# A change to a kernel

A Trainium2 kernel in Tile. Each change is traced through the code before it is run; then its result is given, and at the end why.

## The inputs

From the reference program:

~~~python
D_MODEL = 1024
BATCH = 1
SEQ = 256
DEPTH = 2
N_MIXERS = 2
BLOCK_Q = 128
DA_HEADS = 8
DA_HEAD_DIM = 64
SB_HEADS = 16
SB_HEAD_DIM = 64
REL_BUCKETS = 32
REL_MAX_DIST = 128
MOE_GROUPS = 4
MOE_EXPERTS_PER_GROUP = 8
MOE_TOP_K = 2
MOE_HIDDEN = 512
N_EXPERTS = MOE_GROUPS * MOE_EXPERTS_PER_GROUP
DEEPNORM_ALPHA = (2 * DEPTH) ** 0.25
DEEPNORM_BETA = (8 * DEPTH) ** -0.25
LN_EPS = 1e-5
RMS_EPS = 1e-6
NEG_INF = -1e30
N_DA_LAYERS = (DEPTH + 1) // 2
N_SB_LAYERS = DEPTH // 2
kernel_name = "hybrid_diffattn_stickbreak_hmoe_deepnorm"
~~~

The reference program's inputs, by name, type and shape:

~~~text
x: float32 [1, 256, 1024]
rel_table: float32 [32, 8]
da_wq: float32 [1, 1024, 1024]
da_wk: float32 [1, 1024, 1024]
da_wv: float32 [1, 1024, 1024]
da_wo: float32 [1, 1024, 1024]
da_lq1: float32 [1, 64]
da_lk1: float32 [1, 64]
da_lq2: float32 [1, 64]
da_lk2: float32 [1, 64]
da_subln_g: float32 [1, 128]
sb_wq: float32 [1, 1024, 1024]
sb_wk: float32 [1, 1024, 1024]
sb_wv: float32 [1, 1024, 1024]
sb_wo: float32 [1, 1024, 1024]
ln_mix_g: float32 [2, 1024]
ln_mix_b: float32 [2, 1024]
ln_ffn_g: float32 [2, 1024]
ln_ffn_b: float32 [2, 1024]
moe_w_group: float32 [2, 1024, 4]
moe_b_group: float32 [2, 4]
moe_w_expert: float32 [2, 1024, 32]
moe_b_expert: float32 [2, 32]
moe_w1: float32 [2, 32, 1024, 512]
moe_w3: float32 [2, 32, 1024, 512]
moe_w2: float32 [2, 32, 512, 1024]
~~~

## The kernel

This version passes the check below. Parts that the changes do not touch are left out, as marked.

~~~python
import math
from contextlib import ExitStack
import concourse.bass as bass
import concourse.tile as tile
from concourse import mybir
from concourse._compat import with_exitstack
F32 = mybir.dt.float32
F32R = mybir.dt.float32r
BF = mybir.dt.bfloat16
I32 = mybir.dt.int32
AF = mybir.ActivationFunctionType
OP = mybir.AluOpType
AX = mybir.AxisListType
ET = mybir.EngineType
P = 128
D = 1024
S = 256
NT = S // P
KC = D // P
DEPTH = 2
N_EXP = 32
N_GRP = 4
EPG = 8
HID = 512
BUCKETS = 32
MAX_DIST = 128
ALPHA = (2 * DEPTH) ** 0.25
LAM_INIT = 0.8 - 0.6 * math.exp(0.0)
NEG = -1e30
CAP = 64
GRP = 256 // CAP
VEC = 384
RING = 14
SPLIT = 5
@with_exitstack
def trunk(ctx: ExitStack, tc: tile.TileContext, a, out, dbg=None):
    nc = tc.nc
    ctx.enter_context(tc.manual_schedule())
    cp = ctx.enter_context(tc.tile_pool(name="cp", bufs=1))
    pS = ctx.enter_context(tc.tile_pool(name="pS", bufs=2, space=bass.MemoryType.PSUM))
    pA = ctx.enter_context(tc.tile_pool(name="pA", bufs=2, space=bass.MemoryType.PSUM))
    pY = ctx.enter_context(tc.tile_pool(name="pY", bufs=2, space=bass.MemoryType.PSUM))
    dr = ctx.enter_context(tc.tile_pool(name="dr", bufs=1, space=bass.MemoryType.DRAM))
    rg = ctx.enter_context(tc.tile_pool(name="rg", bufs=RING))
    sp = ctx.enter_context(tc.tile_pool(name="sp", bufs=1))
    sm = ctx.enter_context(tc.tile_pool(name="sm", bufs=2))
    def bankS():
        return pS.tile([P, 2, 512], F32, name="bS")
    def bankA():
        return pA.tile([P, 512], F32, name="bA")
    def bankY():
        return pY.tile([P, 512], F32, name="bY")
    stream = []
    def add_cols(w, h, i):
        v = w.rearrange("(k p) n -> p k n", p=P)
        stream.append((v[:, 4 * i:4 * i + 4, h * 512:(h + 1) * 512], 4, 512))
# ... lines 57 to 75 left out
    def issue():
        n = state["issued"]
        if n == len(stream):
            return
        src, g, w = stream[n]
        t = rg.tile([P, 2048], F32, name="w").rearrange("p (g w) -> p g w", g=g)
        nc.sync.dma_start(t, src)
        ring[n] = t
        state["issued"] = n + 1
    def take(n):
        n0 = state["used"]
        state["used"] = n0 + n
        return [ring.pop(n0 + i) for i in range(n)]
    def refill(n):
        for _ in range(n):
            issue()
    tab = cp.tile([BUCKETS, 8], F32, name="tab")
    nc.sync.dma_start(tab, a["rel_table"])
    pool0 = ExitStack()
    ph0 = pool0.enter_context(tc.tile_pool(name="at0", bufs=1))
    oneh = ph0.tile([P, VEC], F32, name="aT", bufs=3)[0:BUCKETS]
    nc.sync.dma_start(oneh, a["c_bucket"])
    x = cp.tile([P, NT, D], F32, name="x")
# ... lines 99 to 102 left out
    jp = cp.tile([P, P], F32, name="jp")
    nc.gpsimd.iota(jp, pattern=[[1, P]], base=0, channel_multiplier=-1, allow_small_or_imprecise_dtypes=True)
    ident = cp.tile([P, P], F32, name="ident")
    nc.vector.tensor_scalar(ident, jp, 0.0, None, op0=OP.is_equal)
    identb = cp.tile([P, P], BF, name="identb")
    nc.vector.tensor_scalar(identb, jp, 0.0, None, op0=OP.is_equal)
    upb = cp.tile([P, P], BF, name="upb")
    nc.vector.tensor_scalar(upb, jp, 0.0, None, op0=OP.is_gt)
    oneb = cp.tile([P, P], BF, name="oneb")
    nc.vector.memset(oneb, 1.0)
    negu = cp.tile([P, P], F32, name="negu")
    nc.vector.tensor_scalar(negu, jp, 0.0, -1.0, op0=OP.is_le, op1=OP.mult)
    negone = cp.tile([P, P], F32, name="negone")
    nc.vector.memset(negone, -1.0)
    maskb = cp.tile([P, P], BF, name="maskb")
    nc.vector.tensor_scalar(maskb, jp, 0.0, NEG, op0=OP.is_le, op1=OP.mult)
    scaled = cp.tile([P, P], F32, name="scaled")
    nc.vector.tensor_scalar(scaled, ident, ALPHA, None, op0=OP.mult)
    io = cp.tile([P, 256], F32, name="io")
    nc.gpsimd.iota(io, pattern=[[1, 256]], base=1, channel_multiplier=0, allow_small_or_imprecise_dtypes=True)
    order = cp.tile([P, N_EXP], F32, name="order")
    nc.gpsimd.iota(order, pattern=[[-1, N_EXP]], base=N_EXP, channel_multiplier=0, allow_small_or_imprecise_dtypes=True)
    flip = cp.tile([P, P], F32, name="flip")
    nc.gpsimd.iota(flip, pattern=[[1, P]], base=-(P - 1), channel_multiplier=1, allow_small_or_imprecise_dtypes=True)
    nc.vector.tensor_scalar(flip, flip, 0.0, None, op0=OP.is_equal)
    mhalf = cp.tile([P, 16], F32, name="mhalf")
    nc.vector.memset(mhalf, -0.5)
    wr = cp.tile([P, KC, 36], F32, name="wr")
    rb = cp.tile([P, 36], F32, name="rb")
    gcs = [cp.tile([P, 2, KC], F32, name=f"gc{i}") for i in range(DEPTH)]
    fold = cp.tile([P, 72], F32, name="fold")
    def row(ap, n):
        return bass.AP(tensor=ap.tensor, offset=ap.offset, ap=[[0, P], [1, n]])
    def load_layer(layer):
        nc.sync.dma_start(wr[:, :, 0:4], a["moe_w_group"][layer].rearrange("(k p) n -> p k n", p=P))
        nc.sync.dma_start(wr[:, :, 4:36], a["moe_w_expert"][layer].rearrange("(k p) n -> p k n", p=P))
        nc.sync.dma_start(rb[:, 0:4], row(a["moe_b_group"][layer], 4))
        nc.sync.dma_start(rb[:, 4:36], row(a["moe_b_expert"][layer], 32))
        for i, nm in enumerate(("ln_mix_g", "ln_mix_b")):
            nc.sync.dma_start(gcs[layer][:, i, :], a[nm][layer].rearrange("(k p) -> p k", p=P))
    def fold_router(tmp, gc):
        wb = tmp[:, 0:288].rearrange("p (k n) -> p k n", k=KC)
        sums = tmp[:, 288:360]
        nc.vector.tensor_tensor(wb, wr, gc[:, 1, :, None].to_broadcast([P, KC, 36]), op=OP.mult)
        nc.vector.reduce_sum(sums[:, 36:72], wb.rearrange("p k n -> p n k"), axis=AX.X)
        nc.vector.tensor_tensor(wr, wr, gc[:, 0, :, None].to_broadcast([P, KC, 36]), op=OP.mult)
        nc.vector.reduce_sum(sums[:, 0:36], wr.rearrange("p k n -> p n k"), axis=AX.X)
        return sums
    def fold_done(sums):
        ps = bankY()
        nc.tensor.matmul(ps[:, 0:72], negone, sums, start=True, stop=True)
        nc.vector.tensor_copy(fold[:, 0:36], ps[:, 0:36])
        nc.vector.tensor_tensor(fold[:, 36:72], rb, ps[:, 36:72], op=OP.subtract)
    def ln_stats(st, t, h, src):
        nc.vector.bn_stats(st[t][:, h, :], src)
    def ln_tiles():
        return [sm.tile([P, 2, 6], F32, name=f"st{t}") for t in range(NT)]
    def ln_scale(st, t):
        mv = sm.tile([P, 2], F32, name="mv")
        rs = sm.tile([P, 1], F32, name="rs")
        nc.vector.bn_aggr(mv, st[t])
        nc.vector.tensor_scalar(rs, mv[:, 1:2], 1e-5, None, op0=OP.add)
        nc.gpsimd.tensor_tensor(rs, rs, mhalf[:, 0:1], op=OP.pow)
        return mv, rs
    def ln_apply(t, h, src, mv, rs, gt):
        c = slice(h * 512, (h + 1) * 512)
        z = x[:, t, c]
        nc.vector.scalar_tensor_tensor(z, src, mv[:, 0:1], gt[0][h], op0=OP.subtract, op1=OP.mult)
        nc.vector.scalar_tensor_tensor(z, z, rs, gt[1][h], op0=OP.mult, op1=OP.add)
    def halves(t):
        return [x[:, t, 0:512], x[:, t, 512:D]]
    def transpose_x(k, put):
        for t in range(NT):
            ps = bankY()
            for kk in range(4):
                nc.tensor.transpose(ps[:, kk * P:(kk + 1) * P], x[:, t, (k + kk) * P:(k + kk + 1) * P], ident)
            put(t, k, ps.rearrange("p (k n) -> p k n", k=4))
    def split(dh, dl, src, hi=nc.scalar.copy, lo=nc.vector):
        hi(dh, src)
        lo.tensor_tensor(dl, src, dh.bitcast(F32), op=OP.subtract)
    def split_next(hold, engines=None):
        n = hold["n"]
        if n == 64:
            return
        hold["n"] = n + 1
        k = n % 4
        if k == 0:
            hold["w"], = take(1)
        wh = sp.tile([P, 512], F32R, name="wh", bufs=SPLIT)
        wl = sp.tile([P, 512], F32R, name="wl", bufs=SPLIT)
        split(wh, wl, hold["w"][:, k, :],
              *(engines or hold["engines"][n % 2]))
        if k == 3:
            refill(1)
        hold["ready"].append((wh, wl))
    def new_hold(layer):
        even = (nc.vector.tensor_copy if layer else nc.scalar.copy, nc.vector)
        return {"n": 0, "ready": [], "engines": (even, (nc.vector.tensor_copy, nc.gpsimd))}
    def attention(layer, ph, ln_ffn):
        xh = sp.tile([P, KC, S], F32R, name="xh")
        xl = sp.tile([P, KC, S], F32R, name="xl")
        nc.scalar.preload_act_table_set("natural_log_exp_and_others")
        def put_x(t, k, ps):
            split(xh[:, k:k + 4, t * P:(t + 1) * P], xl[:, k:k + 4, t * P:(t + 1) * P], ps)
# ... lines 207 to 211 left out
        def put_o(c, ps, scale=None):
            i = c // 4
            if c % 4 == 0:
                oh[i] = (ph, sp)[i].tile([P, 4, S], F32R, name=("oh", "xh")[i])
                ol[i] = (ph, sp)[i].tile([P, 4, S], F32R, name=("ol", "xl")[i])
            dh, dl = oh[i][:, c % 4, :], ol[i][:, c % 4, :]
            if scale is None:
                split(dh, dl, ps)
            else:
                nc.scalar.activation(dh, ps, AF.Copy, scale=scale)
                nc.vector.scalar_tensor_tensor(dl, ps, scale, dh.bitcast(F32), op0=OP.mult, op1=OP.subtract)
        def proj_T(ps, k, wh, wl):
            for cb in range(4):
                o = ps[cb // 2][:, (cb % 2) * 256:(cb % 2) * 256 + 256]
                cs = slice(cb * P, (cb + 1) * P)
                nc.tensor.matmul(o, wh[:, cs], xh[:, k, :], start=k == 0 and cb % 2 == 0, stop=False,
                                 skip_group_check=True)
                nc.tensor.matmul(o, wh[:, cs], xl[:, k, :], start=False, stop=False, skip_group_check=True)
                nc.tensor.matmul(o, wl[:, cs], xh[:, k, :], start=False, stop=k == KC - 1, skip_group_check=True)
        def proj_N(ps, sh, sl, k, c, wh, wl, ts=range(NT)):
            for t in ts:
                tok = slice(t * P, (t + 1) * P)
                nc.tensor.matmul(ps[t], sh[:, c, tok], wh, start=k == 0, stop=False)
                nc.tensor.matmul(ps[t], sh[:, c, tok], wl, start=False, stop=False)
                nc.tensor.matmul(ps[t], sl[:, c, tok], wh, start=False, stop=k == KC - 1)
        run = (diff_heads if layer == 0 else stick_heads)(ph, put_o)
        side = run.plan
        if layer:
            ln_ffn()
            transpose_x(0, put_x)
        else:
            transpose_x(0, put_x)
            transpose_x(4, put_x)
        while hold["n"] < SPLIT - 1:
            split_next(hold)
        acc = {}
        for u in range(32):
            for f, *args in run.early.get(u, []):
                f(*args)
            if u < 24:
                kind, q = divmod(u, 4)
                if q == 0:
                    ps = [bankA(), bankA()]
                if u == 1 and layer:
                    transpose_x(4, put_x)
                kind %= 3
                for kk in range(2):
                    split_next(hold)
                    k = 2 * q + kk
                    if kind < 2:
                        proj_T(ps, k, *hold["ready"].pop(0))
                    else:
                        proj_N(ps, xh, xl, k, k, *hold["ready"].pop(0))
                if q == 3:
                    if kind < 2:
                        d = ph.tile([P, 4, S], F32, name="qk"[kind] + "T")
                        for b in range(2):
# ... lines 269 to 272 left out
                            elif kind == 0:
                                nc.scalar.mul(dv, sv, 0.125)
                            else:
                                (nc.scalar.copy if b else nc.vector.tensor_copy)(dv, sv)
                        (run.q, run.k)[kind].append(d)
                    else:
                        v = ph.tile([P, NT, 512], F32, name="v")
                        nc.vector.tensor_copy(v[:, 0, :], ps[0])
                        nc.scalar.copy(v[:, 1, :], ps[1])
                        run.v.append(v)
            else:
                i, r = divmod(u - 24, 4)
                h, q = divmod(r, 2)
                if i == 0 and q == 0:
                    if h == 0:
                        acc[h] = [bankA(), bankA()]
                    else:
                        b2 = bankS()
                        acc[h] = [b2[:, 0], b2[:, 1]]
                for kk in range(2):
                    split_next(hold)
                    c = 2 * q + kk
                    if u < 30:
                        proj_N(acc[h], oh[i], ol[i], 4 * i + c, c, *hold["ready"].pop(0))
                if u == 31:
                    for t in range(NT):
                        for c in range(4):
                            proj_N(acc[h], oh[i], ol[i], 4 + c, c, *hold["ready"][c], ts=[t])
            for f, *args in side.get(u, []):
                f(*args)
            if u == 26:
                wb = ph.tile([P, VEC] if layer == 0 else [P, 2, VEC], F32, name="at" if layer == 0 else "l", bufs=2)
                wb = wb if layer == 0 else wb[:, 0]
                sums = fold_router(wb, gcs[layer])
            if u == 28:
                fold_done(sums)
            if u in (29, 31):
# ... lines 310 to 313 left out
                for t in range(NT):
                    z = halves(t)[h]
                    nc.vector.scalar_tensor_tensor(z, z, ALPHA, acc[h][t], op0=OP.mult, op1=OP.add)
                    ln_stats(st, t, h, z)
                    if h:
                        sc.append(ln_scale(st, t))
        xT = [ph.tile([P, 4, S], F32, name=nm) for nm in ("kT", "v")]
        lp = bankY()
        for t in range(NT):
            ts = slice(t * P, (t + 1) * P)
            for i in range(2):
                ps = bankA()
                for kk in range(4):
                    nc.tensor.transpose(ps[:, kk * P:(kk + 1) * P], x[:, t, (4 * i + kk) * P:(4 * i + kk + 1) * P], ident)
                nc.scalar.copy(xT[i][:, :, ts], ps.rearrange("p (k n) -> p k n", k=4))
            for k in range(KC):
                nc.tensor.matmul(lp[:, t * 36:(t + 1) * 36], xT[k // 4][:, k % 4, ts], wr[:, k, :],
                                 start=k == 0, stop=k == KC - 1)
        xh = sp.tile([P, NT, D], F32R, name="xh")
        xl = sp.tile([P, NT, D], F32R, name="xl")
        for t in range(NT):
            mv, rs = sc[t]
            nc.vector.tensor_scalar(x[:, t, :], x[:, t, :], mv[:, 0:1], rs, op0=OP.subtract, op1=OP.mult)
            split(xh[:, t, :], xl[:, t, :], x[:, t, :], nc.scalar.copy, nc.gpsimd)
        return sc, lp, xh, xl
    class Heads:
        def __init__(self):
            self.q, self.k, self.v = [], [], []
            self.early = {}
    def diff_heads(ph, put_o):
        R = Heads()
        lq = ph.tile([P, VEC], F32, name="aT", bufs=3)[:, 0:256].rearrange("p (i n) -> p i n", i=4)
        for i, nm in enumerate(("da_lq1", "da_lk1", "da_lq2", "da_lk2")):
            nc.sync.dma_start(lq[:, i, :], row(a[nm], 64))
        sg = ph.tile([P, 1], F32, name="sg")
        nc.sync.dma_start(sg, a["da_subln_g"].rearrange("o p -> p o"))
        ps = bankY()
        nc.tensor.matmul(ps[0:8, 0:VEC], tab, oneh, start=True, stop=True)
        vec = ph.tile([P, VEC], F32, name="at", bufs=2)[0:8]
        nc.vector.tensor_copy(vec, ps[0:8, 0:VEC])
        nc.vector.memset(vec[:, S:], NEG)
        scr = dr.tile([8, VEC], F32, name="scr")
        nc.sync.dma_start(scr, vec)
        btr = []
        for i in range(2):
            br = ph.tile([P, 4, S], F32, name=("oh", "ol")[i])
# ... lines 360 to 364 left out
        nlam = ph.tile([P, 1], F32, name="nlam")
        def prepare():
            pr = ph.tile([P, VEC], F32, name="at", bufs=2)[:, 0:128].rearrange("p (i n) -> p i n", i=2)
            nc.vector.tensor_tensor(pr, lq[:, 0:4:2, :], lq[:, 1:4:2, :], op=OP.mult)
            ls = ph.tile([P, 2], F32, name="ls")
            nc.vector.reduce_sum(ls, pr, axis=AX.X)
            nc.scalar.activation(ls, ls, AF.Exp)
            nc.vector.tensor_tensor(nlam, ls[:, 1:2], ls[:, 0:1], op=OP.subtract)
            nc.vector.tensor_scalar(nlam, nlam, -LAM_INIT, None, op0=OP.add)
            nc.vector.tensor_scalar(sg, sg, 1.0 - LAM_INIT, None, op0=OP.mult)
        def bias(i):
            if i % 2 == 0:
                R.bt = ph.tile([P, 4, S], F32, name="bt")
            ps = bankY()
            nc.tensor.matmul(ps, flip, btr[i // 2][:, 2 * (i % 2):2 * (i % 2) + 2, :].rearrange("p h n -> p (h n)"),
                             start=True, stop=True)
            nc.scalar.copy(R.bt[:, 2 * (i % 2):2 * (i % 2) + 2, :], ps.rearrange("p (h n) -> p h n", h=2))
        cols = (slice(0, 128), slice(128, 384))
        bcol = (slice(128, 256), slice(0, 256))
        held = {}
        def s1(h):
            sc = bankS()
            qT, kT = R.q[h // 4], R.k[h // 4]
            for t in range(NT):
                for c in range(2):
                    pr_ = slice(c * 64, c * 64 + 64)
                    nc.tensor.matmul(sc[:, c, cols[t]], qT[pr_, h % 4, t * P:(t + 1) * P],
                                     kT[pr_, h % 4, 0:(t + 1) * P], start=True, stop=True, tile_position=(c * 64, 0))
            p = ph.tile([P, 2, VEC], F32, name="f3", bufs=2)
            mx = sm.tile([P, 2, NT], F32, name="mx")
            ss = sm.tile([P, 2, NT], F32, name="ss")
# ... lines 396 to 401 left out
        def s1e(h):
            p, mx, ss = held[h]
            for c in range(2):
                for t in range(NT):
                    nc.scalar.activation(p[:, c, cols[t]], p[:, c, cols[t]], AF.Exp, bias=mx[:, c, t:t + 1],
                                         accum_out=ss[:, c, t:t + 1])
            held[h] = p, ss
        def s2(h):
            p, ss = held.pop(h)
            ri = sm.tile([P, 2, NT], F32, name="ri", bufs=6)
            cf = sm.tile([P, NT], F32, name="cf")
            nc.vector.reciprocal(ri, ss)
            nc.vector.scalar_tensor_tensor(cf, ss[:, 0, :], nlam, ri[:, 1, :], op0=OP.mult, op1=OP.mult)
            at = ph.tile([P, VEC], F32, name="at", bufs=2)
            for t in range(NT):
                nc.vector.scalar_tensor_tensor(at[:, cols[t]], p[:, 1, cols[t]], cf[:, t:t + 1], p[:, 0, cols[t]],
                                               op0=OP.mult, op1=OP.add)
            held[h] = at, ri
        def s3(h):
            at, ri = held.pop(h)
            ps = bankY()
            for b in range(3):
                nc.tensor.transpose(ps[:, b * P:(b + 1) * P], at[:, b * P:(b + 1) * P], ident)
            aT = ph.tile([P, VEC], F32, name="aT", bufs=3)
            nc.scalar.copy(aT, ps[:, 0:VEC])
            held[h] = aT, ri
        def s4(h):
            aT, ri = held.pop(h)
            v = R.v[h // 4]
            if h % 4 == 0:
                R.o = ph.tile([P, NT, 512], F32, name="o")
            po = bankY()
            hs = slice((h % 4) * P, (h % 4 + 1) * P)
            nc.tensor.matmul(po[:, 0:P], aT[:, 0:P], v[:, 0, hs], start=True, stop=True)
            nc.tensor.matmul(po[:, P:2 * P], aT[:, P:2 * P], v[:, 0, hs], start=True, stop=False)
            nc.tensor.matmul(po[:, P:2 * P], aT[:, 2 * P:3 * P], v[:, 1, hs], start=False, stop=True)
            nc.vector.tensor_tensor(R.o[:, :, hs], po[:, 0:256].rearrange("p (t n) -> p t n", t=NT),
                                    ri[:, 0, :, None].to_broadcast([P, NT, P]), op=OP.mult)
        def norm(i):
            ov = R.o[:, :, (i % 2) * 256:(i % 2) * 256 + 256].rearrange("p t (h n) -> p t h n", h=2)
            sq = ph.tile([P, NT, 2, P], F32, name="f3", bufs=2)
            ms = sm.tile([P, NT, 2], F32, name="ms")
            nc.scalar.activation(sq, ov, AF.Square)
            nc.vector.reduce_sum(ms, sq, axis=AX.X)
            nc.vector.tensor_scalar(ms, ms, 1.0 / P, 1e-6, op0=OP.mult, op1=OP.add)
            nc.gpsimd.tensor_tensor(ms, ms, mhalf[:, 0:4].rearrange("p (t h) -> p t h", t=NT), op=OP.pow)
            held[-1 - i] = ov, ms
        def normed(i):
            ov, ms = held.pop(-1 - i)
            nc.vector.tensor_tensor(ov, ov, ms[:, :, :, None].to_broadcast([P, NT, 2, P]), op=OP.mult)
        def turn(h):
            ps = bankY()
            for t in range(NT):
                nc.tensor.transpose(ps[:, t * P:(t + 1) * P], R.o[:, t, (h % 4) * P:(h % 4 + 1) * P], ident)
            put_o(h, ps[:, 0:256], sg)
        R.plan = {u: [] for u in range(32)}
        for u, f, *args in (
# ... lines 459 to 468 left out
            R.plan[u].append((f,) + tuple(args))
        return R
    def stick_heads(ph, put_o):
        R = Heads()
        held = {}
        def l1(c):
            zs = bankS()
            qT, kT = R.q[c // 4], R.k[c // 4]
            for b in range(2):
                for j in range(2):
                    hr = slice(j * 64, j * 64 + 64)
                    o = zs[:, j, 0:256] if b == 0 else zs[:, j, 256:384]
                    nc.tensor.matmul(o, kT[hr, c % 4, b * P:(b + 1) * P], qT[hr, c % 4, b * P:S], start=b == 0,
                                     stop=False, skip_group_check=True, tile_position=(j * 64, 0))
            for j in range(2):
                nc.tensor.matmul(zs[:, j, 0:P], identb, maskb, start=False, stop=False, skip_group_check=True)
                nc.tensor.matmul(zs[:, j, 256:384], identb, maskb, start=False, stop=False, skip_group_check=True)
            l = ph.tile([P, 2, VEC], F32, name="l", bufs=2)
            nc.scalar.activation(l, zs[:, :, 0:VEC], AF.Abs)
# ... lines 488 to 490 left out
        def l2(c):
            zs, l = held[c]
            nc.vector.scalar_tensor_tensor(l, zs[:, :, 0:VEC], 0.0, l, op0=OP.max, op1=OP.add)
        def l3(c):
            zs, sps = held.pop(c)
            for j in range(2):
                z, sp = zs[:, j], sps[:, j]
                nc.tensor.matmul(z[:, 0:256], negu, sp[:, 0:256], start=False, stop=False, skip_group_check=True)
                nc.tensor.matmul(z[:, 256:384], negu, sp[:, 256:384], start=False, stop=False, skip_group_check=True)
                nc.tensor.matmul(z[:, P:256], negone, sp[:, 256:384], start=False, stop=True, skip_group_check=True)
            w = ph.tile([P, 2, VEC], F32, name="wt", bufs=3)
            nc.scalar.activation(w, zs[:, :, 0:VEC], AF.Exp)
            held[c] = w
        def l4(c):
            ws = held.pop(c)
            v = R.v[c // 4]
            ps = bankY()
            for b in range(2):
                for j in range(2):
                    hc = slice((c % 4) * P + j * 64, (c % 4) * P + j * 64 + 64)
                    o = ps[j * 64:(j + 1) * 64, b * P:256]
                    nc.tensor.matmul(o, v[:, b, hc], ws[:, j, 0:256] if b == 0 else ws[:, j, 256:384],
                                     start=b == 0, stop=b == 1, skip_group_check=True)
            put_o(c, ps[:, 0:256])
        R.plan = {u: [] for u in range(32)}
        for c, u1, u3, u4 in ((0, 8, 10, 12), (1, 10, 12, 14), (2, 12, 14, 16), (3, 14, 16, 17), (4, 20, 22, 23),
                              (5, 20, 22, 23), (6, 23, 25, 27), (7, 23, 25, 27)):
            R.early.setdefault(u3, []).append((l2, c))
            for u, r, f in ((u1, 2, l1), (u3, 1, l3), (u4, 0, l4)):
                R.plan[u].append((r, f, c))
        R.plan = {u: [(f, c) for _, f, c in sorted(v, key=lambda i: (i[0], i[2]))] for u, v in R.plan.items()}
        return R
    def moe(layer, ph, norm):
        sc, lp, xh, xl = norm
        gc = gcs[layer]
        lg = sp.tile([P, NT, 36], F32, name="lg")
# ... lines 527 to 531 left out
        def sml(n, nm, dt=F32):
            return sp.tile([P, NT, n], dt, name=nm)
        def best(src, n, nm, out_op, out_scale=None):
# ... lines 535 to 537 left out
            for t in range(NT):
                nc.vector.scalar_tensor_tensor(h[:, t], src[:, t], m[:, t], order[:, N_EXP - n:], op0=OP.is_equal,
                                               op1=OP.mult)
            for t in range(NT):
                nc.vector.reduce_max(m2[:, t], h[:, t], axis=AX.X)
            for t in range(NT):
                if out_scale is None:
                    nc.vector.tensor_scalar(h[:, t], h[:, t], m2[:, t], None, op0=out_op)
                else:
                    nc.vector.tensor_scalar(h[:, t], h[:, t], m2[:, t], out_scale, op0=out_op, op1=OP.mult)
            return m, h
        gm, gneg = best(lg[:, :, 0:4], 4, "g", OP.not_equal, NEG)
        le = sml(N_EXP, "le")
        for t in range(NT):
            nc.vector.tensor_tensor(le[:, t].rearrange("p (g e) -> p g e", g=N_GRP),
                                    lg[:, t, 4:36].rearrange("p (g e) -> p g e", g=N_GRP),
                                    gneg[:, t, :, None].to_broadcast([P, N_GRP, EPG]), op=OP.add)
        m1, h1 = best(le, N_EXP, "a", OP.is_equal)
        for t in range(NT):
            nc.vector.scalar_tensor_tensor(le[:, t], h1[:, t], NEG, le[:, t], op0=OP.mult, op1=OP.add)
        m2, h2 = best(le, N_EXP, "b", OP.is_equal)
        mk = sml(N_EXP, "mk", BF)
        for t in range(NT):
            nc.vector.tensor_tensor(mk[:, t], h1[:, t], h2[:, t], op=OP.add)
        ps = bankY()
        nc.tensor.matmul(ps[:, 0:32], upb, mk[:, 0, :], start=True, stop=True)
        nc.tensor.matmul(ps[:, 32:64], oneb, mk[:, 0, :], start=True, stop=False)
        nc.tensor.matmul(ps[:, 32:64], upb, mk[:, 1, :], start=False, stop=True)
        nc.tensor.matmul(ps[:, 64:96], oneb, mk[:, 0, :], start=True, stop=False)
        nc.tensor.matmul(ps[:, 64:96], oneb, mk[:, 1, :], start=False, stop=True)
        pos = sml(N_EXP, "pos")
        nc.vector.scalar_tensor_tensor(pos, ps[:, 0:64].rearrange("p (t e) -> p t e", t=NT), 1.0, mk,
                                       op0=OP.add, op1=OP.mult)
        cnt = sp.tile([1, N_EXP], I32, name="cnt")
        nc.vector.tensor_copy(cnt, ps[0:1, 64:96])
        gate = sml(N_EXP, "gate")
        def finish_gates():
            ge = sml(4, "ge")
            nc.vector.tensor_tensor(ge, lg[:, :, 0:4], gm.to_broadcast([P, NT, 4]), op=OP.subtract)
            ex = sml(1, "ex")
            nc.vector.tensor_tensor(ex, m2, m1, op=OP.subtract)
            nc.scalar.activation(ge, ge, AF.Exp)
            nc.scalar.activation(ex, ex, AF.Exp)
            nc.scalar.preload_act_table_set("silu_and_others")
            gs = sml(1, "gs")
            nc.vector.reduce_sum(gs, ge, axis=AX.X)
            den = sml(1, "den")
            nc.vector.scalar_tensor_tensor(den, ex, 1.0, gs, op0=OP.add, op1=OP.mult)
            w1 = sml(1, "w1")
            nc.vector.reciprocal(w1, den)
            w2 = sml(1, "w2")
            nc.vector.tensor_tensor(w2, ex, w1, op=OP.mult)
            for t in range(NT):
                nc.vector.tensor_scalar(gate[:, t], h1[:, t], w1[:, t], None, op0=OP.mult)
            for t in range(NT):
                nc.vector.scalar_tensor_tensor(gate[:, t], h2[:, t], w2[:, t], gate[:, t], op0=OP.mult, op1=OP.add)
        acc = []
        for t in range(NT):
            b2 = bankS()
            acc.append([b2[:, 0], b2[:, 1]])
        def gather(g):
            oh = ph.tile([P, NT, GRP, CAP], F32R, name="oh", bufs=2)
            for t in range(NT):
                nc.vector.tensor_tensor(oh[:, t], io[:, None, 0:CAP].to_broadcast([P, GRP, CAP]),
                                        pos[:, t, g * GRP:(g + 1) * GRP, None].to_broadcast([P, GRP, CAP]),
                                        op=OP.is_equal)
            xg = ph.tile([P, KC, GRP * CAP], F32, name="xg", bufs=2)
            def step(i, bank=bankA):
                k = 2 * i
                ps = bank()
                for kk in range(2):
                    c = slice((k + kk) * P, (k + kk + 1) * P)
                    n = 0
                    for t in range(NT):
                        for part in (xh, xl):
                            nc.tensor.matmul(ps[:, kk * 256:kk * 256 + 256], part[:, t, c],
                                             oh[:, t].rearrange("p e c -> p (e c)"), start=n == 0, stop=n == 3)
                            n += 1
                for kk in range(2):
                    sv, g, b = ps[:, kk * 256:kk * 256 + 256], gc[:, 0, k + kk:k + kk + 1], gc[:, 1, k + kk:k + kk + 1]
                    if i % 2:
                        nc.scalar.activation(xg[:, k + kk, :], sv, AF.Identity, scale=g, bias=b)
                    else:
                        nc.vector.tensor_scalar(xg[:, k + kk, :], sv, g, b, op0=OP.mult, op1=OP.add)
            return xg, step
        def combine(gT, yh, yl, last=False):
            for t in range(NT):
                for y in (yh, yl):
                    for h in range(2):
                        r = slice(h * 64, h * 64 + 64)
                        nc.tensor.matmul(acc[t][h], gT[r, t * P:(t + 1) * P], y[r, :], start=False,
                                         stop=last and y is yl, skip_group_check=True, tile_position=(h * 64, 0))
        def marks(e, ids, tag):
            n = ids.shape[1]
            gg = ph.tile([P, NT, P // n, n], F32, name="gg" + tag, bufs=1 if tag else 2)
            for t in range(NT):
                nc.vector.tensor_scalar(gg[:, t], ids[:, None, :].to_broadcast([P, P // n, n]), pos[:, t, e:e + 1],
                                        None, op0=OP.is_equal)
            return gg.rearrange("p t a b -> p t (a b)")
        def gates(e, gg, tag, bank):
            ps = bank()
            for t in range(NT):
                nc.tensor.transpose(ps[:, t * P:(t + 1) * P], gg[:, t], ident)
            for t in range(NT):
                nc.tensor.matmul(ps[:, S:S + 1], gg[:, t], gate[:, t, e:e + 1], start=t == 0, stop=t == NT - 1)
            gT = ph.tile([P, S], F32R, name="gT" + tag, bufs=1 if tag else 2)
            nc.scalar.copy(gT, ps[:, 0:S])
            gs = ph.tile([P, 1], F32, name="gv" + tag, bufs=1 if tag else 2)
            nc.vector.tensor_copy(gs, ps[:, S:S + 1])
            return gT, gs
        def narrow(e, xs, ids, C, w1, w3, w2, fill, tag, between=None, first=None):
            nt = P // C
            W = 2 * HID // nt
            nch = W // P
            bank = bankY if tag else bankA
            gg = marks(e, ids, tag)
            ps = bank()
            if first is not None:
                first(0)
            for k in range(KC):
                if first is not None and k % 2 == 0:
                    first(k // 2 + 1)
                for j in range(nt):
                    w = (w1, w3)[2 * j // nt][k // 4]
                    j2 = j % (nt // 2)
                    nc.tensor.matmul(ps[j * C:(j + 1) * C, 0:W], xs(k), w[:, k % 4, j2 * W:(j2 + 1) * W],
                                     start=k == 0, stop=k == KC - 1, skip_group_check=True, tile_position=(0, j * C))
            if between is not None:
                between()
            u = ph.tile([P, W], F32, name="u")
            nc.vector.tensor_copy(u[:, 0:256], ps[:, 0:256])
            if W > 256:
                nc.scalar.copy(u[:, 256:W], ps[:, 256:W])
            gT, gs = gates(e, gg, tag, bank)
            ps = bank()
            for c in range(nch):
                nc.tensor.transpose(ps[:, c * P:(c + 1) * P], u[:, c * P:(c + 1) * P], ident)
            pv = ps[:, 0:W].rearrange("p (c n) -> p c n", c=nch)
            fill()
            s = ph.tile([P, nch, 64], F32, name="s")
            nc.scalar.activation(s, pv[:, :, 0:64], AF.Silu)
            hT = ph.tile([P, nt // 2, nch, C], F32, name="hT")
            for h in range(nt // 2):
                nc.vector.tensor_tensor(hT[:, h], s[:, :, h * C:(h + 1) * C], pv[:, :, 64 + h * C:64 + (h + 1) * C],
                                        op=OP.mult)
            hT = hT.rearrange("p h c n -> p (h c) n")
            yt = "m" if tag else ""
            yh = ph.tile([P, 512], F32R, name="yh" + yt)
            yl = ph.tile([P, 512], F32R, name="yl" + yt)
            ps = bankY()
            for m in range(4):
                for j in range(nt):
                    nc.tensor.matmul(ps[j * C:(j + 1) * C, :], hT[:, m], w2[m // 2][:, m % 2, j * 512:(j + 1) * 512],
                                     start=m == 0, stop=m == 3, skip_group_check=True, tile_position=(0, j * C))
            nc.scalar.activation(yh, ps, AF.Copy, scale=gs)
            nc.vector.scalar_tensor_tensor(yl, ps, gs, yh.bitcast(F32), op0=OP.mult, op1=OP.subtract)
            return gT, yh, yl
        def gather_over(e, ids, n, tag):
            oh = ph.tile([P, NT, n], F32, name="oh" + tag)
            for t in range(NT):
                nc.vector.tensor_scalar(oh[:, t], ids, pos[:, t, e:e + 1], None, op0=OP.is_equal)
            xg = ph.tile([P, KC, n], F32, name="xg" + tag)
            g = min(KC, 512 // n)
            for k in range(0, KC, g):
                ps = bankY()
                for kk in range(g):
                    for t in range(NT):
                        nc.tensor.matmul(ps[:, kk * n:(kk + 1) * n], x[:, t, (k + kk) * P:(k + kk + 1) * P],
                                         oh[:, t], start=t == 0, stop=t == NT - 1)
                (nc.scalar.copy if k else nc.vector.tensor_copy)(
                    xg[:, k:k + g, :], ps[:, 0:g * n].rearrange("p (k n) -> p k n", k=g))
            return xg
        def more(e, b0, C, w1, w3, w2):
            ids = io[:, b0:b0 + C]
            tag = f"m{C}"
            xg = gather_over(e, ids, C, tag)
            combine(*narrow(e, lambda k: xg[:, k, :], ids, C, w1, w3, w2, lambda: None, tag))
        xg, step0 = gather(0)
        def first(i):
            if i < 4:
                step0(i, bankY)
            else:
                finish_gates()
        def norm_rows(pre, tag):
            rows = sp.tile([P, 512], F32, name=tag, bufs=SPLIT)
            tiles = [[], []]
            for i in range(2):
                for h in range(2):
                    r = rows[64 * i + 32 * h:64 * i + 32 * h + 1, :]
                    nc.scalar.dma_start(r, a[pre + "gb"[i]][layer:layer + 1, h * 512:(h + 1) * 512])
            for i in range(2):
                for h in range(2):
                    r = rows[64 * i + 32 * h:64 * i + 32 * h + 1, :]
                    g = sp.tile([P, 512], F32, name=("wh", "wl")[i], bufs=SPLIT)
                    nc.gpsimd.partition_broadcast(g, r, channels=P)
                    tiles[i].append(g)
            return tiles
        gt = norm_rows("ln_mix_", "wh")
        for i in range(2):
            for h in range(2):
                for t in range(NT):
                    v = x[:, t, h * 512:(h + 1) * 512]
                    nc.gpsimd.tensor_tensor(v, v, gt[i][h], op=(OP.mult, OP.add)[i])
        if dbg:
            dbg(f"mix{layer}", x)
        gt = norm_rows("ln_ffn_", "wl")
        if layer + 1 < DEPTH:
            load_layer(layer + 1)
        pend = None
        for e in range(N_EXP):
            if e % GRP == 0:
                if e:
                    xg = nxt
                if e + GRP < N_EXP:
                    nxt, step = gather(e // GRP + 1)
            w = take(6)
            w1, w3, w2 = (w[0], w[2]), (w[1], w[3]), (w[4], w[5])
            def fill():
                if pend is not None:
                    combine(*pend)
                    return
                for t in range(NT):
                    for h in range(2):
                        nc.tensor.matmul(acc[t][h], scaled, x[:, t, h * 512:(h + 1) * 512], start=True, stop=False,
                                         skip_group_check=True)
            es = slice((e % GRP) * CAP, (e % GRP + 1) * CAP)
            def overflow():
                n = nc.values_load(cnt[0:1, e:e + 1], engines=[ET.PE, ET.Activation, ET.DVE], min_val=0, max_val=S)
                with tc.If(n > 64):
                    more(e, 64, 64, w1, w3, w2)
                    with tc.If(n > 128):
                        more(e, 128, 64, w1, w3, w2)
                        with tc.If(n > 192):
                            more(e, 192, 64, w1, w3, w2)
            pend = narrow(e, lambda k: xg[:, k, es], io[:, 0:CAP], CAP, w1, w3, w2, fill, "", overflow,
                          first if e == 0 else None)
            refill(6)
            if e // GRP + 1 < N_EXP // GRP:
                step(e % GRP)
        hold = new_hold(1)
        if layer + 1 < DEPTH:
            for _ in range(2):
                split_next(hold, (nc.scalar.copy, nc.gpsimd))
        combine(*pend, last=True)
        st = ln_tiles()
        sc = []
        for t in range(NT):
            for h in range(2):
                ln_stats(st, t, h, acc[t][h])
            sc.append(ln_scale(st, t))
        def finish():
            for h in range(2):
                for t in range(NT):
                    ln_apply(t, h, acc[t][h], *sc[t], gt)
        return finish, hold
    for layer in range(DEPTH):
        if layer == 0:
            with pool0:
                norm = attention(layer, ph0, None)
        else:
            with tc.tile_pool(name=f"at{layer}", bufs=1) as ph:
                norm = attention(layer, ph, finish)
        with tc.tile_pool(name=f"moe{layer}", bufs=1) as ph:
            finish = moe(layer, ph, norm)
    finish[0]()
    ov = out[0].rearrange("(t p) d -> p t d", p=P)
    for t in range(NT):
        nc.sync.dma_start(ov[:, t, :], x[:, t, :])
_INS = ["x", "rel_table", "da_wq", "da_wk", "da_wv", "da_wo", "da_lq1", "da_lk1", "da_lq2", "da_lk2", "da_subln_g",
        "sb_wq", "sb_wk", "sb_wv", "sb_wo", "ln_mix_g", "ln_mix_b", "ln_ffn_g", "ln_ffn_b",
        "moe_w_group", "moe_b_group", "moe_w_expert", "moe_b_expert", "moe_w1", "moe_w3", "moe_w2"]
def _buckets():
    import numpy as np
    n = np.maximum(255 - np.arange(VEC), 0)
    exact = BUCKETS // 2
    big = exact + (np.log(np.maximum(n, 1).astype(np.float32) / exact) / math.log(MAX_DIST / exact)
                   * (BUCKETS - exact)).astype(np.int32)
    b = np.where(n < exact, n, np.minimum(big, BUCKETS - 1))
    return (np.arange(BUCKETS)[:, None] == b[None, :]).astype(np.float32)
def _build(inputs, dbg_make=None):
    import numpy as _np
    import concourse.bacc as _bacc
    import concourse.tile as _tile
    from concourse import mybir as _mybir
    nc = _bacc.Bacc("TRN2", target_bir_lowering=False, num_devices=1)
    arrays, args = {}, {}
    for name in _INS + ["c_bucket"]:
        a = _buckets() if name == "c_bucket" else _np.ascontiguousarray(inputs[name])
        arrays[f"in_{name}_dram"] = a
        args[name] = nc.dram_tensor(f"in_{name}_dram", a.shape, _mybir.dt.from_np(a.dtype), kind="ExternalInput").ap()
    out = nc.dram_tensor("out_0_dram", (1, S, D), F32, kind="ExternalOutput").ap()
    with _tile.TileContext(nc) as tc:
        trunk(tc, args, out, dbg_make(nc) if dbg_make else None)
    return nc, arrays
def kernel(**inputs):
    from concourse.bass_utils import run_bass_kernel_spmd as _run
    nc, arrays = _build(inputs)
    r = _run(nc, [arrays], core_ids=[0])
    return r.results[0]["out_0_dram"]
~~~

## The check

Each version is built for the chip and then run in the instruction-level simulator with its race detector on. The run must end, and the outputs must be finite and agree with the reference within bounds. A version can fail by a data race, a semaphore race, a deadlock, NaN or inf, wrong values, a read of memory that it has not written, or a refusal by the build. The simulator fills memory that was never written with NaN and refuses most reads of bytes that still belong to an earlier tile. Tile gives a tile its slot at its first write; tiles of one tag take their slots in the order in which the code first writes them, while other ready work may be reordered; a deadlock over slots is found when the kernel is built.

## Change 1, to the kernel above

~~~diff
--- before.py
+++ after.py
@@ -620,37 +620,37 @@
                     else:
                         nc.vector.tensor_scalar(xg[:, k + kk, :], sv, g, b, op0=OP.mult, op1=OP.add)
             return xg, step
-        def combine(gT, yh, yl, last=False):
+        def combine(gT, gs, yh, yl, last=False):
             for t in range(NT):
                 for y in (yh, yl):
                     for h in range(2):
                         r = slice(h * 64, h * 64 + 64)
                         nc.tensor.matmul(acc[t][h], gT[r, t * P:(t + 1) * P], y[r, :], start=False,
                                          stop=last and y is yl, skip_group_check=True, tile_position=(h * 64, 0))
-        def marks(e, ids, tag):
-            n = ids.shape[1]
-            gg = ph.tile([P, NT, P // n, n], F32, name="gg" + tag, bufs=1 if tag else 2)
-            for t in range(NT):
-                nc.vector.tensor_scalar(gg[:, t], ids[:, None, :].to_broadcast([P, P // n, n]), pos[:, t, e:e + 1],
-                                        None, op0=OP.is_equal)
+        def marks(e, b0, C, tag):
+            gg = ph.tile([P, NT, P // C, C], F32, name="gg" + tag)
+            for t in range(NT):
+                nc.vector.tensor_scalar(gg[:, t], io[:, None, b0:b0 + C].to_broadcast([P, P // C, C]),
+                                        pos[:, t, e:e + 1], None, op0=OP.is_equal)
             return gg.rearrange("p t a b -> p t (a b)")
-        def gates(e, gg, tag, bank):
+        def gates(e, gg, gT, gs, bank):
             ps = bank()
             for t in range(NT):
                 nc.tensor.transpose(ps[:, t * P:(t + 1) * P], gg[:, t], ident)
             for t in range(NT):
                 nc.tensor.matmul(ps[:, S:S + 1], gg[:, t], gate[:, t, e:e + 1], start=t == 0, stop=t == NT - 1)
-            gT = ph.tile([P, S], F32R, name="gT" + tag, bufs=1 if tag else 2)
             nc.scalar.copy(gT, ps[:, 0:S])
-            gs = ph.tile([P, 1], F32, name="gv" + tag, bufs=1 if tag else 2)
-            nc.vector.tensor_copy(gs, ps[:, S:S + 1])
-            return gT, gs
-        def narrow(e, xs, ids, C, w1, w3, w2, fill, tag, between=None, first=None):
+            nc.scalar.copy(gs, ps[:, S:S + 1])
+        def outputs(tag):
+            n = 1 if tag else 2
+            return (ph.tile([P, S], F32R, name="gT" + tag, bufs=n), ph.tile([P, 1], F32, name="gv" + tag, bufs=n),
+                    ph.tile([P, 512], F32R, name="xgm" if tag else "yh"), ph.tile([P, 512], F32R, name="yl" + tag))
+        def expert(e, b0, C, xs, w1, w3, w2, tag, out, fill=None, between=None, first=None):
+            gT, gs, yh, yl = out
+            bank = bankY if tag else bankA
             nt = P // C
             W = 2 * HID // nt
-            nch = W // P
-            bank = bankY if tag else bankA
-            gg = marks(e, ids, tag)
+            gg = marks(e, b0, C, tag)
             ps = bank()
             if first is not None:
                 first(0)
@@ -664,34 +664,30 @@
                                      start=k == 0, stop=k == KC - 1, skip_group_check=True, tile_position=(0, j * C))
             if between is not None:
                 between()
-            u = ph.tile([P, W], F32, name="u")
-            nc.vector.tensor_copy(u[:, 0:256], ps[:, 0:256])
-            if W > 256:
-                nc.scalar.copy(u[:, 256:W], ps[:, 256:W])
-            gT, gs = gates(e, gg, tag, bank)
+            u = ph.tile([P, HID], F32, name="u")
+            nc.vector.tensor_copy(u[:, 0:W // 2], ps[:, 0:W // 2])
+            nc.scalar.copy(u[:, W // 2:W], ps[:, W // 2:W])
+            gates(e, gg, gT, gs, bank)
             ps = bank()
-            for c in range(nch):
+            for c in range(W // P):
                 nc.tensor.transpose(ps[:, c * P:(c + 1) * P], u[:, c * P:(c + 1) * P], ident)
-            pv = ps[:, 0:W].rearrange("p (c n) -> p c n", c=nch)
-            fill()
-            s = ph.tile([P, nch, 64], F32, name="s")
+            if fill is not None:
+                fill()
+            pv = ps[:, 0:W].rearrange("p (c n) -> p c n", n=P)
+            s = ph.tile([P, 4, 64], F32, name="s")[:, 0:W // P]
+            hT = ph.tile([P, 4, 64], F32, name="hT")[:, 0:W // P]
             nc.scalar.activation(s, pv[:, :, 0:64], AF.Silu)
-            hT = ph.tile([P, nt // 2, nch, C], F32, name="hT")
-            for h in range(nt // 2):
-                nc.vector.tensor_tensor(hT[:, h], s[:, :, h * C:(h + 1) * C], pv[:, :, 64 + h * C:64 + (h + 1) * C],
-                                        op=OP.mult)
-            hT = hT.rearrange("p h c n -> p (h c) n")
-            yt = "m" if tag else ""
-            yh = ph.tile([P, 512], F32R, name="yh" + yt)
-            yl = ph.tile([P, 512], F32R, name="yl" + yt)
+            nc.vector.tensor_tensor(hT, s, pv[:, :, 64:P], op=OP.mult)
             ps = bankY()
-            for m in range(4):
+            for c in range(W // P):
                 for j in range(nt):
-                    nc.tensor.matmul(ps[j * C:(j + 1) * C, :], hT[:, m], w2[m // 2][:, m % 2, j * 512:(j + 1) * 512],
-                                     start=m == 0, stop=m == 3, skip_group_check=True, tile_position=(0, j * C))
+                    h, q = divmod(j, nt // 2)
+                    m = q * 2 + c
+                    nc.tensor.matmul(ps[j * C:(j + 1) * C, :], hT[:, c, q * C:(q + 1) * C],
+                                     w2[m // 2][:, m % 2, h * 512:(h + 1) * 512], start=c == 0, stop=c == W // P - 1,
+                                     skip_group_check=True, tile_position=(0, j * C))
             nc.scalar.activation(yh, ps, AF.Copy, scale=gs)
             nc.vector.scalar_tensor_tensor(yl, ps, gs, yh.bitcast(F32), op0=OP.mult, op1=OP.subtract)
-            return gT, yh, yl
         def gather_over(e, ids, n, tag):
             oh = ph.tile([P, NT, n], F32, name="oh" + tag)
             for t in range(NT):
@@ -707,11 +703,11 @@
                 (nc.scalar.copy if k else nc.vector.tensor_copy)(
                     xg[:, k:k + g, :], ps[:, 0:g * n].rearrange("p (k n) -> p k n", k=g))
             return xg
-        def more(e, b0, C, w1, w3, w2):
-            ids = io[:, b0:b0 + C]
-            tag = f"m{C}"
-            xg = gather_over(e, ids, C, tag)
-            combine(*narrow(e, lambda k: xg[:, k, :], ids, C, w1, w3, w2, lambda: None, tag))
+        def more(e, b0, w1, w3, w2):
+            xg = gather_over(e, io[:, b0:b0 + CAP], CAP, "m")
+            out = outputs("m")
+            expert(e, b0, CAP, lambda k: xg[:, k, :], w1, w3, w2, "m", out)
+            combine(*out)
         xg, step0 = gather(0)
         def first(i):
             if i < 4:
@@ -743,7 +739,21 @@
         gt = norm_rows("ln_ffn_", "wl")
         if layer + 1 < DEPTH:
             load_layer(layer + 1)
-        pend = None
+        def count(e):
+            return nc.values_load(cnt[0:1, e:e + 1], engines=[ET.PE, ET.Activation, ET.DVE], min_val=0, max_val=S)
+        def overflow(e, n, w1, w3, w2):
+            with tc.If(n > CAP):
+                more(e, CAP, w1, w3, w2)
+                with tc.If(n > 2 * CAP):
+                    more(e, 2 * CAP, w1, w3, w2)
+                    with tc.If(n > 3 * CAP):
+                        more(e, 3 * CAP, w1, w3, w2)
+        def start_sums():
+            for t in range(NT):
+                for h in range(2):
+                    nc.tensor.matmul(acc[t][h], scaled, x[:, t, h * 512:(h + 1) * 512], start=True, stop=False,
+                                     skip_group_check=True)
+        done = None
         for e in range(N_EXP):
             if e % GRP == 0:
                 if e:
@@ -752,33 +762,32 @@
                     nxt, step = gather(e // GRP + 1)
             w = take(6)
             w1, w3, w2 = (w[0], w[2]), (w[1], w[3]), (w[4], w[5])
+            c0 = (e % GRP) * CAP
+            n = count(e)
+            res = outputs("")
             def fill():
-                if pend is not None:
-                    combine(*pend)
-                    return
-                for t in range(NT):
-                    for h in range(2):
-                        nc.tensor.matmul(acc[t][h], scaled, x[:, t, h * 512:(h + 1) * 512], start=True, stop=False,
-                                         skip_group_check=True)
-            es = slice((e % GRP) * CAP, (e % GRP + 1) * CAP)
-            def overflow():
-                n = nc.values_load(cnt[0:1, e:e + 1], engines=[ET.PE, ET.Activation, ET.DVE], min_val=0, max_val=S)
-                with tc.If(n > 64):
-                    more(e, 64, 64, w1, w3, w2)
-                    with tc.If(n > 128):
-                        more(e, 128, 64, w1, w3, w2)
-                        with tc.If(n > 192):
-                            more(e, 192, 64, w1, w3, w2)
-            pend = narrow(e, lambda k: xg[:, k, es], io[:, 0:CAP], CAP, w1, w3, w2, fill, "", overflow,
-                          first if e == 0 else None)
+                if done is None:
+                    start_sums()
+                else:
+                    combine(*done)
+            def run(C, **kw):
+                expert(e, 0, C, lambda k: xg[:, k, c0:c0 + C], w1, w3, w2, "", res, fill, **kw)
+            if e == 0:
+                run(CAP, between=lambda: overflow(e, n, w1, w3, w2), first=first)
+            else:
+                with tc.If(n > 32) as cmp:
+                    run(CAP, between=lambda: overflow(e, n, w1, w3, w2))
+                with cmp.Else():
+                    run(32)
             refill(6)
             if e // GRP + 1 < N_EXP // GRP:
                 step(e % GRP)
+            done = res
         hold = new_hold(1)
         if layer + 1 < DEPTH:
             for _ in range(2):
                 split_next(hold, (nc.scalar.copy, nc.gpsimd))
-        combine(*pend, last=True)
+        combine(*done, last=True)
         st = ln_tiles()
         sc = []
         for t in range(NT):
~~~

### Trace

1. Hunks in the diff's order.
 - `combine` takes `gs` as a fourth tuple member and does not read it.
 - `marks` takes `b0, C` in place of `ids`; tag `gg` goes from 2 buffers to the pool's 1.
 - `gates` receives `gT, gs`, and the `gs` copy moves from `nc.vector` to `nc.scalar`.
 - `outputs(tag)` creates the `gT`, `gv`, `yh` and `yl` tiles; the overflow `yh` takes the tag `xgm`.
 - `narrow` becomes `expert`: `u` is fixed at [P, 512], `s` and `hT` are sliced, and the w2 loop is reindexed.
 - `more` uses `outputs("m")`.
 - `count`, `overflow` and `start_sums` are lifted out of the loop.
 - The expert loop gains `If(n > 32)`/`Else`, with `done = res`.

2. Does the C=32 arithmetic give the right sum? nt=4, W=256. For j=0..3, `(w1, w3)[2*j//nt]` gives w1, w1, w3, w3 and j2 gives 0, 1, 0, 1. So rows j*32..j*32+31 of `ps` hold a w1 or w3 column half. After the two transposes, `pv[:, c, 0:64]` is w1 with q=0 in columns 0:32 and q=1 in 32:64, and `pv[:, c, 64:P]` is w3 likewise. `hT[:, c, q*32:(q+1)*32]` is hidden chunk 2q+c, and `m = q * 2 + c` selects exactly that chunk of w2. Output rows j = 2h+q hold half h, partial q. `combine` contracts 64 rows of half h with `gT`, whose four 32-row copies mark the same tokens, so the two partials add. The values agree.

3. C=64: nt=2, W=512, q=0, h=j, m=c for c=0..3. This is the former product. `hT[:, 0:4]` is full, and the u copies cover 0:256 and 256:512. For C=32 they cover 0:128 and 128:256, all of the width that is read. Start flags: each j writes its own 32- or 64-partition block. The Trainium skill's PSUM page says that `first_mm` clears the bank only on the quadrants written, so the j groups do not clear one another.

4. Are the operands legal? `nc.scalar.copy(gs, ps[:, S:S+1])` reads fp32 PSUM and writes SBUF on ScalarE, which is allowed. `expert` puts nothing on GpSimd, so an engine list of PE, Activation and DVE covers every engine used inside the branches. `cnt` is written by `nc.vector.tensor_copy(cnt, ps[0:1, 64:96])` before the loop, so the earlier load has its data.

5. Does the shared tag `xgm` clash? `gather_over(..., "m")` makes `xg` as "xg" + "m", [P, 8, 64] F32 = 2048 bytes; `outputs("m")` makes `yh` as `xgm`, 512 F32R = 2048 bytes. First writes in code order: xg, then yh at the end of `expert`. xg's last reads are the w1/w3 matmuls, ahead of yh. The next `more`, nested deeper, writes its xg after `combine(*out)` has read yh. One slot is enough.

6. Do the one-buffer tags `gg`, `u`, `s`, `hT` hold up? Each is created inside `expert`, written and last read there. The If branch's tiles have no reader in Else, and the Else tiles come later. A nested `more` uses `ggm`, and the outer `u`, `s` and `hT` are first written after `between()`. These close.

7. Do the outputs crossing iterations hold up? Counts from `outputs("")`: `gT` and `gv` have 2 slots. `yh` and `yl` carry no `bufs`, and the pool is `tc.tile_pool(name=f"moe{layer}", bufs=1)`, so one slot each. The tiles are created before the If, but the slot is given at the first write, `nc.scalar.activation(yh, ps, AF.Copy, scale=gs)`.

8. Iteration e=0: no `If(n > 32)`. `fill` runs `start_sums`, then yh_0 takes the one yh slot and yl_0 the one yl slot. `done = res` hands them on.

9. Iteration e=1, in the order the code is traced. If branch: `run(CAP)` calls `fill`, so `combine(*done)` reads yh_0 and yl_0; further on the branch writes yh_1 for the first time. Else branch: `run(32)` calls `fill` again, so `combine(*done)` reads yh_0 and yl_0 a second time in the code, and then writes yh_1, the same tile.

10. Which reads hold back yh_0's slot? A tile's release depends on all its accessors, and the Else `combine` is one of them. yh_1 asks for the slot inside the If branch, where yh_0 still has the Else reads ahead of it. If and Else bodies are scheduled as discrete units, and Else must follow its If, so the Else reads cannot be pulled in front of the write in the If body. The write of yh_1 waits for the release of yh_0; that release waits for the Else body, which lies behind the write. This is a cycle with one slot.

11. Could the exclusivity of the branches at run time open it? Only one body executes, but slots are decided while building, over the traced code, where both bodies contain accessors. No printed line gives a release at a branch's end. The former code had one `combine(*pend)` per expert, ahead of the single write of yh, so one slot was enough; the duplicated read is new.

12. Does `gT` close by contrast? gT_1 takes the second slot while gT_0 awaits the Else read. At e=2, gT_2 needs gT_0, whose last reader is the Else of e=1, already passed. Two slots suffice there, and `gv` is no worse. So the cycle is specific to `yh` and `yl`.

13. Remaining places. `w` tiles are read in both branches, and `refill(6)` comes after them, so no ring slot is asked for inside a branch. `xg` and `nxt` have two slots, and `step` runs outside the If. `bankA` tiles live within one branch. The `acc` banks are accumulated with `start=False` after e=0. The last `combine(*done, last=True)` stands outside any branch. None adds a fault. The left-out lines of `attention`, `best`, `diff_heads` and `stick_heads` do not decide this.

14. Weighing: the arithmetic, operands and shared tags hold. The one fault found is the single `yh`/`yl` slot, asked for in the If body while the Else body still reads the previous expert's tile. It is met at e=1 of layer 0, whatever the routing counts, and at build time. The forecast is a slot deadlock; the remaining doubt is whether releases are reckoned per branch.

Verdict before the run: it deadlocks (chance of passing: 17 in 100).

### Result

The version deadlocked.

~~~text
DeadlockException: Deadlock detected!
Tile yh_2095 (needed by I-2409, InstActivation from kernel.py::689) is waiting for a slot of tag 'yh' (without tag= or offset=, a tile's tag is its name) of pool 'moe0' (bufs=1); all of that tag's slots are held by yh_1684.
If the tiles on a line above must be live at the same time, raise bufs= for their tag or give some of them another tag.
  line 843, in kernel: nc, arrays = _build(inputs)
  line 838, in _build: with _tile.TileContext(nc) as tc:
~~~

## Trying a fix

Step 10 found it: yh_2095, first written by I-2409 (the If body's `nc.scalar.activation(yh, ps, AF.Copy, scale=gs)`), needs the one `yh` slot of `moe0`, held by yh_1684, which the later Else `combine` still reads. `yl` has the same single slot; both need the two that `gT` has.

~~~diff
--- before.py
+++ after.py
@@ -645,5 +645,6 @@
             n = 1 if tag else 2
             return (ph.tile([P, S], F32R, name="gT" + tag, bufs=n), ph.tile([P, 1], F32, name="gv" + tag, bufs=n),
-                    ph.tile([P, 512], F32R, name="xgm" if tag else "yh"), ph.tile([P, 512], F32R, name="yl" + tag))
+                    ph.tile([P, 512], F32R, name="xgm" if tag else "yh", bufs=n),
+                    ph.tile([P, 512], F32R, name="yl" + tag, bufs=n))
         def expert(e, b0, C, xs, w1, w3, w2, tag, out, fill=None, between=None, first=None):
             gT, gs, yh, yl = out
~~~

With two slots, each new `yh` or `yl` replaces the tile from two experts back, whose last reader is the previous expert's Else. `xgm` and `ylm` keep one. The cost is 4096 bytes per partition: the printed `moe` tiles then total about 42592, equal to the printed tiles of `at0`, which already fits at that depth. Left-out allocations or a further fault across the branches remain the risk; passing is likely. Chance of passing: 86 in 100.

The patched version passed the check.

The patched version passed, though not run on a chip: two slots for `yh` and `yl` end the build's deadlock and keep both branches whole. The message names `yh` alone; that `yl` needs a second slot too is read from the code, since it has the same readers and its first write stands in the same body. That cures it, at a cost of 4096 bytes per partition; the pass bears out that they fit, not the total of 42592, which rests on printed tiles alone. One `combine(*done)` ahead of the `If` is another place, untested; it gives up the combine's place inside `expert`.

## Why change 1 failed

The rule is that a tile's slot is free only after all its accessors in the traced code, and that the `If` and `Else` bodies are ordered as discrete units, one behind the other. It comes from how Tile allots slots while the kernel is built, before any branch is taken. Before the change one `combine(*pend)` per expert stood ahead of the next `yh` and `yl` writes, so one slot sufficed.

On a chip. The build stops while the instructions are being ordered, so no program exists and nothing reaches a chip.

The trace in hindsight. Steps 7, 9 and 10 decided it, and they hold. Step 12 counted two slots for `gT` and `gv`, and the repair gives `yh` and `yl` the same count. Step 14 left open whether releases are reckoned per branch, against step 11; the deadlock, gone with a second slot, shows that it did not here. Step 5's shared tag `xgm` keeps its one slot in the patched version, which passed.

To carry over. When a tile carried from one iteration to the next has a reader that stands in the code after its successor's first write and cannot be pulled in front of it, the tag needs a slot for each, or one of the tiles needs another tag, or the reader must move ahead of that write (here, ahead of the `If`). Reads in both an If and its Else, with the successor written in the If body, are such a case: the Else reader keeps the old tile live past that write, although only one body runs.
